# Two adaptive-norm layers: gated token mixing, differential paged attention, mixture of experts

A Trainium2 kernel in raw Bass, and a series of changes to it. Each change is traced through the code, then its result is given.

Each engine runs its own instruction stream, and semaphores, many of them counted by `Tally` objects, order the streams. The sync engine loads weights and paged keys and values into the six slots of `wring`, partly in `Fori` loops, and reuses a slot once `pj_done` or `keys_used` shows that its last reader has finished. The tensor engine writes `group` results to four `pj` banks, which the scalar engine evacuates, and `small` batches to two `tb` banks, which the vector engine takes with `batch()` and gives back with `empty`. The vector engine hands operands to the tensor engine through `op_ready`, and asks the scalar engine for functions through `act_in`, with replies on `act_out`. The gpsimd engine loads small inputs and the page table and stores some of the outputs.

## The inputs

The reference program's inputs, by name, type and shape:

~~~text
x_prompt: float32 [1, 256, 1024]
x_sample: float32 [8, 1, 1024]
cache_k: float32 [80, 128, 8, 2, 64]
cache_v: float32 [80, 128, 8, 128]
page_table: int32 [8, 8]
c_prompt: float32 [1, 1024]
c_sample: float32 [8, 1024]
ada_w: float32 [2, 1024, 6144]
ada_b: float32 [2, 6144]
ln_g: float32 [2, 2, 1024]
ln_b: float32 [2, 2, 1024]
a_w_in: float32 [1, 1024, 2048]
a_ln_g: float32 [1, 1024]
a_ln_b: float32 [1, 1024]
a_w_s: float32 [1, 8, 128, 128]
a_b_s: float32 [1, 8, 128]
a_w_out: float32 [1, 1024, 1024]
kv_w_k: float32 [1024, 1024]
kv_w_v: float32 [1024, 1024]
b_w_q: float32 [1, 1024, 1024]
b_lam_q1: float32 [1, 64]
b_lam_k1: float32 [1, 64]
b_lam_q2: float32 [1, 64]
b_lam_k2: float32 [1, 64]
b_subln_g: float32 [1, 128]
b_w_o: float32 [1, 1024, 1024]
router_w: float32 [1024, 16]
router_bias: float32 [16]
moe_w_gate: float32 [2, 16, 1024, 512]
moe_w_up: float32 [2, 16, 1024, 512]
moe_w_down: float32 [2, 16, 512, 1024]
~~~

## The kernel

This version passes the check below. Parts that the changes do not touch are left out, as marked.

~~~python
import math
from contextlib import ExitStack, contextmanager
import numpy as np
import concourse.bass as bass
from concourse import mybir
F32 = mybir.dt.float32
I32 = mybir.dt.int32
ALU = mybir.AluOpType
ACT = mybir.ActivationFunctionType
AX = mybir.AxisListType
P = 128
D = 1024
C = D // P
TP = 256
NB = 8
T = TP + NB
DEPTH = 2
NE = 16
EG = 4
FE = 512
FB = FE // P
H = 8
HD = 64
PAST = 1024
PAGE = 128
NPG = PAST // PAGE
POOLN = 80
ROT = HD // 4
ALPHA = (2 * DEPTH) ** 0.25
EPS = 1e-5
LAM_INIT = 0.8 - 0.6 * math.exp(-0.3 * 1)
NEG = -1e30
SLOTS = 6
TILE = 4096
NBANK = 4
NR = 1 + NB
K_ID, K_ROT, K_ONE, K_MEAN, K_MASK, K_COS, K_SIN = 0, 128, 256, 384, 512, 768, 768 + T
K_N = 768 + 2 * T
V_LNG, V_LNB, V_AG, V_AB, V_SUB, V_N = 0, 32, 64, 72, 80, 81
def constants():
# ... lines 41 to 43 left out
    for c in range(2):
        for i in range(half):
            a, b = c * HD + i, c * HD + half + i
            k[b, K_ROT + a] = -1.0
            k[a, K_ROT + b] = 1.0
    k[:, K_ONE:K_ONE + P] = 1.0
    k[:, K_MEAN:K_MEAN + P] = 1.0 / D
    k[:, K_MASK + P:K_MASK + 2 * P] = np.where(
# ... lines 52 to 56 left out
    for c in range(2):
        for r in range(2):
            a = c * HD + r * half
            k[a:a + half, K_COS:K_COS + T] = np.cos(ang)
            k[a:a + half, K_SIN:K_SIN + T] = np.sin(ang)
    return k
class Tally:
    def __init__(self, sem):
        self.sem, self.n, self.turn = sem, 0, None
    def add(self, k=1):
        self.n += k
        return self.value()
    def value(self, back=0):
        v = self.n - back
        return v if self.turn is None else self.turn + v
@contextmanager
def turns(eng, count, per):
    before = {t: t.n for t in per}
    with eng.Fori(0, count) as i:
        for t, k in per.items():
            t.turn = i * k
        yield i
    for t, k in per.items():
        assert t.n - before[t] == k, (t.sem, t.n - before[t], k)
        t.turn = None
        t.n = before[t] + k * count
def build(nc, a, o):
    with ExitStack() as ctx:
        def sb(name, shape, dt=F32):
            return ctx.enter_context(nc.sbuf_tensor(name, shape, dt))
        def sem(name):
            return ctx.enter_context(nc.semaphore(name))
        wring = sb("wring", [P, SLOTS, TILE])
        kst = sb("kst", [P, K_N])
        xT = sb("xT", [P, C, T])
        hT = sb("hT", [P, C, T])
# ... lines 93 to 109 left out
        mT = sb("mT", [P, 48, NR])
        rs = sb("rs", [P, T])
        epsc = sb("epsc", [P, 1])
        lgT = sb("lgT", [NE, T])
# ... lines 114 to 122 left out
        ptab = sb("ptab", [1, NB * NPG], I32)
        lamx = sb("lamx", [P, 4, HD])
        lams = sb("lams", [1, 5])
        nlam = sb("nlam", [P, 1])
# ... lines 127 to 145 left out
        upT = tokB[:, :, :].rearrange("p b n -> p (b n)")[:, 0:FB * T].rearrange("p (f t) -> p f t", f=FB)
        ident = kst[:, K_ID:K_ID + P]
        qbc = yT[:, :, :].rearrange("p c t -> p (c t)")[:, 0:2 * D].rearrange("p (b n) -> p b n", b=2)
        prod = sqT[:, :, :].rearrange("p c t -> p (c t)")[:, 0:2 * D]
        sS, sE = tokB[:, 0, :], tokB[:, 1, :]
        ksm = ws[:, :, :].rearrange("p g n -> p (g n)")
        osb = bsb[:, :, :].rearrange("p g n -> p (g n)")
        qtok = wsT[:, :, :].rearrange("p g n -> p (g n)")
        pj = [ctx.enter_context(nc.psum_tensor(f"pj{i}", [P, 512], F32)) for i in range(NBANK)]
        tb = [ctx.enter_context(nc.psum_tensor(f"tb{i}", [P, 512], F32)) for i in range(2)]
        st = [ctx.enter_context(nc.psum_tensor(f"st{i}", [P, T], F32)) for i in range(2)]
        consts_in, rows_in, x_in, small_in, table_in = (
            sem(n) for n in ("consts_in", "rows_in", "x_in", "small_in", "table_in"))
        slot_in = [sem(f"slot{i}_in") for i in range(SLOTS)]
        stored = {n: sem(f"{n}_stored") for n in ("cv", "kp", "ks", "vp", "vs", "yp", "ys")}
        pool_own = sem("pool_own")
        ws_masked = sem("ws_masked")
        c_silu = sem("c_silu")
        pj_done, pj_evac = sem("pj_done"), sem("pj_evac")
        tb_done, tb_evac = sem("tb_done"), sem("tb_evac")
        st_done = sem("st_done")
        dve_own = sem("dve_own")
        op_ready = sem("op_ready")
        act_in = sem("act_in")
        act_out = sem("act_out")
        sq_ready = sem("sq_ready")
        a_ready = sem("a_ready")
        acc_done = sem("acc_done")
        keys_used = sem("keys_used")
        at = {}
        block = ctx.enter_context(nc.Block())
        @block.tensor
        def _(pe):
            g, b, sd = Tally(pj_done), Tally(tb_done), Tally(st_done)
            op, an, sqn = Tally(op_ready), Tally(a_ready), Tally(sq_ready)
            loads = [0] * SLOTS
            banks = [0]
            def loaded(s, k=1, turn=0):
                loads[s] += 16 * k
                pe.wait_ge(slot_in[s], turn + loads[s])
            def operand():
                pe.wait_ge(op_ready, op.add())
            def squares():
                pe.wait_ge(sq_ready, sqn.add())
            def group(rows, n, pairs):
                k = banks[0]
                banks[0] += 1
                if k >= NBANK:
                    pe.wait_ge(pj_evac, g.value(NBANK - 1))
                out = pj[k % NBANK][0:rows, 0:n]
                for j, (lhsT, rhs) in enumerate(pairs):
                    m = pe.matmul(out, lhsT, rhs, start=(j == 0), stop=(j == len(pairs) - 1))
                m.then_inc(pj_done, 1)
                g.add()
            def small(parts):
                if b.n >= 2:
                    pe.wait_ge(tb_evac, b.value(1))
                bank = tb[b.n % 2]
                for (rows, c0, n), fn in parts:
                    m = fn(bank[0:rows, c0:c0 + n])
                m.then_inc(tb_done, 1)
                b.add()
            def emptied():
                pe.wait_ge(tb_evac, b.value())
            def tr(src, rows=P):
                return lambda dst: pe.transpose(dst, src, ident[0:rows, 0:rows])
            def mm(lhsT, rhs, start=True, stop=True):
                return lambda dst: pe.matmul(dst, lhsT, rhs, start=start, stop=stop)
            def project(s, src, turn=0):
                loaded(s, turn=turn)
                w = wring[:, s, :].rearrange("p (k n) -> p k n", n=512)
                for f in range(4):
                    group(P, T, [(w[:, k, f * P:(f + 1) * P], src[:, k, :]) for k in range(C)])
            def stat(src, which):
                for k in range(C):
                    m = pe.matmul(st[which][:, :], kst[:, K_MEAN:K_MEAN + P], src[:, k, :],
                                  start=(k == 0), stop=(k == C - 1))
                m.then_inc(st_done, 1)
                sd.add()
            def norm(src):
                stat(src, 0)
                squares()
                stat(sqT, 1)
            def to_tokens(src):
                for q in range(2):
                    small([((NB, c * P, P), tr(src[:, 4 * q + c, TP:T])) for c in range(4)])
                for j in range(2):
                    for q in range(2):
                        small([((P, c * P, P), tr(src[:, 4 * q + c, j * P:(j + 1) * P])) for c in range(4)])
            row_group = {}
            def ada_tile(l, n, s):
                loaded(s)
                w = wring[:, s, :].rearrange("p (k n) -> p k n", n=512)
                group(NR, 512, [(cT[:, k, :], w[:, k, :]) for k in range(C)])
                row_group[n] = g.n
            def ada_turn(l, n):
                pe.wait_ge(pj_evac, row_group[n])
                small([((P, 16 * c, NR), tr(mrow[:, n % 2, c * P:(c + 1) * P], NR)) for c in range(4)])
                at[f"turn{l}_{n}"] = b.n
            pe.wait_ge(consts_in, 16)
            pe.wait_ge(rows_in, 16 * 8)
            small([((P, 0, V_N), tr(vrow, V_N)), ((P, P, 96), tr(arow, 96))])
            pe.wait_ge(c_silu, 1)
            small([((P, 16 * c, NR), tr(crow[:, c * P:(c + 1) * P], NR)) for c in range(C)])
            pe.wait_ge(x_in, 32)
            for j in range(2):
                for q in range(2):
                    small([((P, c * P, P), tr(tokB[:, j, (4 * q + c) * P:(4 * q + c + 1) * P])) for c in range(4)])
            small([((P, 16 * c, NB), tr(tokA[0:NB, 2, c * P:(c + 1) * P], NB)) for c in range(C)])
            for n in range(12):
                ada_tile(0, n, n % SLOTS)
# ... lines 257 to 260 left out
            for q in range(2):
                small([((P, c * P, P), tr(ws[:, 4 * q + c, :])) for c in range(4)])
            operand()
            for n in range(4):
# ... lines 265 to 272 left out
            for q in range(4):
                small([((P, P * (2 * i + j), P), mm(tokA[:, j, (2 * q + i) * P:(2 * q + i + 1) * P], wsT[:, 2 * q + i, :]))
                       for i in range(2) for j in range(2)])
            operand()
# ... lines 277 to 281 left out
            def moe(l):
                operand()
                small([((NE, 0, T), mm(rw[:, k, :], hT[:, k, :], k == 0, k == C - 1)) for k in range(C)])
                emptied()
                small([((n, NE * j, NE), tr(lgT[:, j * P:j * P + n], NE)) for j, n in enumerate((P, P, NB))])
                operand()
                small([((NE, P * j, n), tr(lg[0:n, j, :], n)) for j, n in enumerate((P, P, NB))])
                emptied()
                for e in range(NE):
                    small([((P, 0, T), mm(ident[0:NE, e:e + 1].to_broadcast([NE, P]), lgT[:]))])
                at[f"moe{l}"] = g.n
                def step(s3, up, par, turn=0):
                    if up:
                        project(s3, hT, turn)
                        project(s3 + 1, hT, turn)
                    if par is not None:
                        loaded(s3 + 2, turn=turn)
                        pe.wait_ge(a_ready, an.add())
                        w = wring[:, s3 + 2, :].rearrange("p (k n) -> p k n", n=D)
                        for d in range(C):
                            group(P, T, [(w[:, k, d * P:(d + 1) * P], aT[:, par, k, :]) for k in range(FB)])
# ... lines 303 to 310 left out
                step(3, True, 0)
                step(0, False, 1)
                at[f"moe{l}_end"] = g.n
            moe(0)
            operand()
            norm(yT)
            operand()
            for s in (0, 1, 3, 4):
                project(s, xT)
            at["kv"] = g.n
            for n, s in enumerate((5, 2, 0, 1)):
                ada_tile(1, n, s)
                if n:
                    ada_turn(1, n - 1)
            ada_turn(1, 3)
            operand()
            for s in (3, 4):
                project(s, hT)
            at["q"] = g.n
            for src, ready in ((uT, at["kv"]), (cqT, at["q"])):
                pe.wait_ge(pj_evac, ready)
                for h in range(H):
                    small([((P, 0, T), mm(kst[:, K_ROT:K_ROT + P], src[:, h, :]))])
            operand()
            for q in range(2):
                small([((NB, c * P, P), tr(cqT[:, 4 * q + c, TP:T])) for c in range(4)])
            operand()
            for c in range(2):
                small([((P, 0, 64), mm(kst[HD * c:HD * (c + 1), K_ONE:K_ONE + P], rs[HD * c:HD * (c + 1), 0:64]))])
            operand()
            small([((P, 0, 1), mm(kst[0:1, K_ONE:K_ONE + P], lams[0:1, 4:5]))])
            to_tokens(uT)
            at["k_tok"] = b.n
            to_tokens(zT)
            at["v2_tok"] = b.n
            at["spread"] = g.n
            at["key_loads"] = list(loads)
            for s in range(NB):
                for n in range(2):
                    group(P, 512, [(ident[0:NB, s:s + 1].to_broadcast([NB, P]), qtok[0:NB, n * 512:(n + 1) * 512])])
                ada_tile(1, 4 + s, 4 + s % 2)
                if s:
                    ada_turn(1, 3 + s)
            ada_turn(1, 11)
            operand()
            small([((P, 0, P), tr(smx))])
            emptied()
            small([((1, 0, P), tr(scol[:]))])
            emptied()
            small([((P, 0, P), mm(kst[0:1, K_ONE:K_ONE + P], srow))])
            operand()
            small([((P, 0, P), mm(kst[:, K_ONE:K_ONE + P], smx))])
            for s in range(4):
                loads[s] += 64 * 4
            operand()
            at["values"] = g.n
            for h in range(H):
                seq = h
                for c in range(2):
                    small([((P, P * j, (j + 1) * P), mm(cqT[HD * c:HD * (c + 1), h, j * P:(j + 1) * P],
                                                        uT[HD * c:HD * (c + 1), h, 0:(j + 1) * P])) for j in range(2)])
                par = 2 * (seq % 2)
                for k in range(2):
                    loaded(par + k, 4)
                def values(n):
                    group(H, 512, [(sW[:, seq, p, :], wring[:, par + p // 4, (p % 4) * D + n * 512:(p % 4) * D + (n + 1) * 512])
                                   for p in range(NPG)])
                values(0)
                for j in range(2):
                    operand()
                    small([((P, P * t, P), tr(pex[:, j, 0, t * P:(t + 1) * P])) for t in range(j + 1)])
                values(1)
                for j in range(2):
                    pe.wait_ge(tb_evac, b.value(1))
                    small([((P, 0, P), mm(tokA[:, t, h * P:(h + 1) * P], pwT[:, j, t, :], t == 0, t == j))
                           for t in range(j + 1)])
                pe.wait_ge(pj_evac, g.n)
                small([((P, H * c, H), tr(osb[0:H, c * P:(c + 1) * P], H)) for c in range(C)])
                at[f"rows{h}"] = b.n
            squares()
            for h in range(H):
                small([((P, 0, T), mm(kst[:, K_ONE:K_ONE + P], sqT[:, h, :]))])
            at["rms"] = b.n
            operand()
# ... lines 395 to 407 left out
        def _(sp):
            free = [None] * SLOTS
            done = [0]
            def slot(s, n=512):
                return wring[:, s, :].rearrange("p (k n) -> p k n", n=n)
            def load(s, src, groups, n=512):
                if free[s]:
                    sp.wait_ge(*free[s])
                sp.dma_start(slot(s, n), src).then_inc(slot_in[s], 16)
                done[0] += groups
                free[s] = (pj_done, done[0])
            def columns(name, n, l=None):
                w = a[name] if l is None else a[name][l]
                return w.rearrange("(k p) n -> p k n", p=P)[:, :, n * 512:(n + 1) * 512]
            sp.dma_start(kst[:], a["consts"]).then_inc(consts_in, 16)
            sp.dma_start(crow[0:1, :], a["c_prompt"]).then_inc(rows_in, 16)
            sp.dma_start(crow[1:NR, :], a["c_sample"]).then_inc(rows_in, 16)
# ... lines 425 to 438 left out
            def moe_loads(l):
# ... lines 440 to 442 left out
                def step(s, e):
                    if e < NE:
                        load(s, gate[e], 4)
                        load(s + 1, up[e], 4)
                    if e > 0:
                        load(s + 2, down[e - 1], 8, D)
# ... lines 449 to 452 left out
                with sp.Fori(0, 6) as i:
                    for k in range(2):
                        s = 3 - 3 * k
                        e = i * 2 + (3 + k)
                        for slot_, src, n, used in ((s, gate[bass.ds(e, 1)], 512, 4), (s + 1, up[bass.ds(e, 1)], 512, 8),
                                                    (s + 2, down[bass.ds(e - 1, 1)], D, 16)):
                            sp.wait_ge(pj_done, i * 32 + (first + 16 * k + used))
                            sp.dma_start(slot(slot_, n), src.rearrange("a p k n -> p (a k) n")).then_inc(slot_in[slot_], 16)
                last = first + 16 * 13
                done[0] = last + 16
                for k, s in ((-1, 3), (0, 0)):
                    for j, used in enumerate((4, 8, 16)):
                        free[s + j] = (pj_done, last + 16 * k + used)
                step(3, 15)
                step(0, 16)
                assert done[0] == at[f"moe{l}_end"]
            moe_loads(0)
            for s, n in ((0, 0), (1, 1)):
                load(s, columns("kv_w_k", n), 4)
            for s, n in ((3, 0), (4, 1)):
                load(s, columns("kv_w_v", n), 4)
            for n, s in enumerate((5, 2, 0, 1)):
                load(s, columns("ada_w", n, 1), 1)
            for s, n in ((3, 0), (4, 1)):
                load(s, columns("b_w_q", n, 0), 4)
            assert done[0] == at["spread"]
            keys = a["cache_k"].rearrange("g p h c d -> g p (h c d)")
            vals = a["cache_v"].rearrange("g p h e -> g p (h e)")
            def pages(cache, seq, k, s):
                with sp.Fori(0, 4) as i:
                    page = sp.value_load(ptab[0:1, bass.ds(seq * NPG + 4 * k + i, 1)], min_val=0, max_val=POOLN - 1)
                    sp.dma_start(wring[:, s, bass.ds(i * D, D)],
                                 cache[bass.ds(page, 1)].rearrange("a p n -> p (a n)")).then_inc(slot_in[s], 16)
            sp.wait_ge(table_in, 16)
            spread = at["spread"]
            for seq in range(2):
                for k in range(2):
                    sp.wait_ge(*free[2 * seq + k])
                    pages(keys, seq, k, 2 * seq + k)
                sp.wait_ge(*free[4 + seq])
                sp.dma_start(slot(4 + seq), columns("ada_w", 4 + seq, 1)).then_inc(slot_in[4 + seq], 16)
            ada1 = a["ada_w"][1].rearrange("(k p) n -> p k n", p=P)
            with sp.Fori(0, 3) as t:
                for seq in range(2):
                    for k in range(2):
                        sp.wait_ge(keys_used, t * 4 + (2 * seq + k + 1))
                        pages(keys, t * 2 + (2 + seq), k, 2 * seq + k)
                    sp.wait_ge(pj_done, t * 6 + (spread + 3 * (seq + 1)))
                    sp.dma_start(slot(4 + seq), ada1[:, :, bass.ds(t * 1024 + (6 + seq) * 512, 512)]).then_inc(slot_in[4 + seq], 16)
            for seq in range(2):
                for k in range(2):
                    sp.wait_ge(keys_used, 12 + 2 * seq + k + 1)
                    pages(vals, seq, k, 2 * seq + k)
            for n in range(2):
                sp.wait_ge(pj_done, spread + 3 * (7 + n))
                sp.dma_start(slot(4 + n), columns("b_w_o", n, 0)).then_inc(slot_in[4 + n], 16)
            values = at["values"]
            with sp.Fori(0, 3) as t:
                for seq in range(2):
                    for k in range(2):
                        sp.wait_ge(pj_done, t * 4 + (values + 2 * (seq + 1)))
                        pages(vals, t * 2 + (2 + seq), k, 2 * seq + k)
            free[0] = free[1] = (pj_done, values + 14)
            free[2] = free[3] = (pj_done, values + 16)
            free[4] = (pj_done, values + 20)
            free[5] = (pj_done, values + 24)
            done[0] = values + 24
            moe_loads(1)
            sp.wait_ge(tb_evac, at["y_tok"])
            sp.dma_start(o["y_prompt"][0].rearrange("(j p) d -> p j d", p=P), tokA[:, 0:2, :]).then_inc(stored["yp"], 16)
            sp.dma_start(o["y_sample"].rearrange("b t d -> (b t) d"), tokA[0:NB, 2, :]).then_inc(stored["ys"], 16)
            for n in stored:
                sp.wait_ge(stored[n], 16)
        @block.gpsimd
        def _(pool):
            pool.dma_start(ptab[:], a["page_table"].rearrange("(o b) n -> o (b n)", o=1)).then_inc(table_in, 16)
            pool.dma_start(ws[:], a["a_w_s"][0].rearrange("g i j -> i g j")).then_inc(small_in, 16)
            pool.dma_start(bsb[:], a["a_b_s"].to_broadcast([P, 8, P])).then_inc(small_in, 16)
            pool.dma_start(ws00[:], a["a_w_s"][0:1, :, 0, 0].to_broadcast([P, 8]),
                           allow_slow_non_contiguous=True).then_inc(small_in, 16)
            pool.dma_start(rw[:], a["router_w"].rearrange("(k p) e -> p k e", p=P)).then_inc(small_in, 16)
            pool.dma_start(rbias[:], a["router_bias"].rearrange("(o e) -> o e", o=1).to_broadcast([P, NE])).then_inc(small_in, 16)
            for n, name in enumerate(("b_lam_q1", "b_lam_k1", "b_lam_q2", "b_lam_k2")):
                pool.dma_start(lamv[:, n, :], a[name]).then_inc(small_in, 16)
            pool.memset(epsc[:], EPS).then_inc(pool_own, 1)
            pool.iota(kint[:], pattern=[[-1, NE]], base=NE, channel_multiplier=0).then_inc(pool_own, 1)
            pool.wait_ge(pool_own, 2)
            pool.tensor_copy(kidx[:], kint[:]).then_inc(pool_own, 1)
            pool.wait_ge(small_in, 16 * 9)
            pool.affine_select(out=ws[:], in_=ws[:], compare_op=ALU.is_ge, fill=0.0, base=0,
                               pattern=[[0, 8], [-1, P]], channel_multiplier=1).then_inc(ws_masked, 1)
            pool.wait_ge(tb_evac, at["v_tok"])
            pool.dma_start(o["chunk_v_sample"].rearrange("l b t d -> (l b t) d"), tokA[0:NB, 2, :]).then_inc(stored["cv"], 16)
            pool.wait_ge(tb_evac, at["k_tok"])
            pool.dma_start(o["k_prompt"][0].rearrange("(j p) h c d -> p j (h c d)", p=P), tokB[:]).then_inc(stored["kp"], 16)
            pool.dma_start(o["k_sample"].rearrange("b t h c d -> (b t) (h c d)"), ksm[0:NB, :]).then_inc(stored["ks"], 16)
            pool.wait_ge(tb_evac, at["v2_tok"])
            pool.dma_start(o["v_prompt"][0].rearrange("(j p) h e -> p j (h e)", p=P), tokA[:, 0:2, :]).then_inc(stored["vp"], 16)
            pool.dma_start(o["v_sample"].rearrange("b t h e -> (b t) (h e)"), tokA[0:NB, 2, :]).then_inc(stored["vs"], 16)
        @block.scalar
        def _(act):
            g, inp, an, acc = Tally(pj_evac), Tally(act_in), Tally(a_ready), Tally(acc_done)
            banks = [0]
            def evac(dst, func=ACT.Copy, rows=P, n=T):
                bank = pj[banks[0] % NBANK]
                banks[0] += 1
                act.wait_ge(pj_done, g.add())
                act.activation(dst, bank[0:rows, 0:n], func).then_inc(pj_evac, 1)
            def answer(dst, src, func, **kw):
                act.wait_ge(act_in, inp.add())
                act.activation(dst, src, func, **kw).then_inc(act_out, 1)
            sd = Tally(st_done)
            def square(src):
                act.wait_ge(act_in, inp.add())
                act.activation(sqT[:], src, ACT.Square).then_inc(sq_ready, 1)
            def norm(src):
                square(src)
                act.wait_ge(st_done, sd.add(2))
                act.activation(rs[:], st[1][:, :], ACT.Sqrt, bias=epsc[:, 0:1]).then_inc(act_out, 1)
            def rows(l, n):
                if n >= 2:
                    act.wait_ge(tb_done, at[f"turn{l}_{n - 2}"])
                evac(mrow[:, n % 2, :], rows=NR, n=512)
# ... lines 576 to 588 left out
                def up(par, wait):
                    for f in range(FB):
                        evac(aT[:, par, f, :], ACT.Silu)
                    if wait:
                        act.wait_ge(a_ready, an.add())
                    for f in range(FB):
                        evac(upT[:, f, :])
                def down(wait):
                    if wait:
                        act.wait_ge(acc_done, acc.add())
                    for d in range(C):
                        evac(sqT[:, d, :])
# ... lines 601 to 624 left out
            for s in range(NB):
                if s >= 2:
                    act.wait_ge(keys_used, 2 * (s - 1))
                for n in range(2):
                    evac(qbc[:, s % 2, n * 512:(n + 1) * 512], n=512)
# ... lines 630 to 632 left out
            for h in range(H):
                for j in range(2):
                    n = (j + 1) * P
                    act.wait_ge(act_in, inp.add())
                    act.activation(pex[:, j, 0, 0:n], psc[:, j, 0, 0:n], ACT.Exp, bias=pst[:, j, 0:1],
                                   accum_out=pst[:, j, 2:3]).then_inc(act_out, 1)
# ... lines 639 to 654 left out
        def _(dve):
            own, tbe, op, inp, out = Tally(dve_own), Tally(tb_evac), Tally(op_ready), Tally(act_in), Tally(act_out)
            an, acc, gp = Tally(a_ready), Tally(acc_done), Tally(pj_evac)
            sd = Tally(st_done)
            def link(ins):
                ins.then_inc(dve_own, 1)
                dve.wait_ge(dve_own, own.add())
            def last_empty():
                dve.wait_ge(tb_evac, tbe.value())
            def batch():
                dve.wait_ge(tb_done, tbe.value() + 1)
                return tb[tbe.n % 2]
            def empty(ins):
                ins.then_inc(tb_evac, 1)
                tbe.add()
            def ready(ins):
                ins.then_inc(op_ready, 1)
                dve.wait_ge(op_ready, op.add())
            def ask(ins):
                ins.then_inc(act_in, 1)
                inp.add()
            def answered(n=1):
                dve.wait_ge(act_out, out.add(n))
            def mod_rows(l, n):
                bank = batch()[:, 0:64].rearrange("p (c r) -> p c r", r=16)[:, :, 0:NR]
                plus = 1.0 if (n // 2) % 3 else 0.0
                bias = adabT[:, 48 * l + 4 * n:48 * l + 4 * n + 4].unsqueeze(2).to_broadcast([P, 4, NR])
                empty(dve.scalar_tensor_tensor(mT[:, 4 * n:4 * n + 4, :], bank, plus, bias, ALU.add, ALU.add))
            def modulate(sh, sc):
                for c in range(C):
                    dve.tensor_scalar(hT[:, c, 0:TP], xT[:, c, 0:TP], mT[:, sc + c, 0:1], mT[:, sh + c, 0:1],
                                      ALU.mult, ALU.add)
                link(dve.tensor_tensor(hT[:, :, TP:T], xT[:, :, TP:T], mT[:, sc:sc + C, 1:NR], ALU.mult))
                ready(dve.tensor_tensor(hT[:, :, TP:T], hT[:, :, TP:T], mT[:, sh:sh + C, 1:NR], ALU.add))
            def residual(gate, groups):
                link(dve.tensor_scalar(xT[:], xT[:], ALPHA, None, ALU.mult))
                if groups:
                    dve.wait_ge(pj_evac, groups)
                for c in range(C):
                    dve.scalar_tensor_tensor(yT[:, c, 0:TP], yT[:, c, 0:TP], mT[:, gate + c, 0:1], xT[:, c, 0:TP],
                                             ALU.mult, ALU.add)
                link(dve.tensor_tensor(yT[:, :, TP:T], yT[:, :, TP:T], mT[:, gate:gate + C, 1:NR], ALU.mult))
                ready(dve.tensor_tensor(yT[:, :, TP:T], yT[:, :, TP:T], xT[:, :, TP:T], ALU.add))
            def across(x):
                return x.unsqueeze(1).to_broadcast([P, C, T])
            def norm(src, dst, g0, b0):
                dve.wait_ge(st_done, sd.add())
                ask(dve.tensor_tensor(src, src, across(st[0][:, :]), ALU.subtract))
                sd.add()
                answered()
                link(dve.reciprocal(rs[:], rs[:]))
                link(dve.tensor_tensor(src, src, across(rs[:]), ALU.mult))
                for c in range(C):
                    i = dve.tensor_scalar(dst[:, c, :], src[:, c, :], vT[:, g0 + c:g0 + c + 1], vT[:, b0 + c:b0 + c + 1],
                                          ALU.mult, ALU.add)
                return i
            def tokens(sample, prompt):
                for q in range(2):
                    empty(dve.tensor_copy(sample[0:NB, q * 512:(q + 1) * 512], batch()[0:NB, :]))
                for j in range(2):
                    for q in range(2):
                        empty(dve.tensor_copy(prompt[:, j, q * 512:(q + 1) * 512], batch()[:, :]))
# ... lines 717 to 735 left out
            for q in range(4):
# ... lines 737 to 740 left out
                dve.tensor_tensor(uT[:, 2 * q:2 * q + 2, 0:TP], uT[:, 2 * q:2 * q + 2, 0:TP], psc[:, q % 2, :, :], ALU.mult)
            mix = rs[:, 0:64].rearrange("p (c b) -> p c b", b=NB)
            link(dve.tensor_tensor(mix, zT[:, :, TP:T], ws00[:].unsqueeze(2).to_broadcast([P, C, NB]), ALU.mult))
            link(dve.tensor_tensor(mix, mix, bsb[:, :, 0:1].to_broadcast([P, C, NB]), ALU.add))
# ... lines 745 to 747 left out
            def reduce(dst, src, op):
                link(dve.tensor_reduce(dst, src, AX.X, op))
            def first_max(dst, src, keys, shape):
                reduce(one[:], src, ALU.max)
                link(dve.tensor_tensor(dst, src, one[:].to_broadcast(shape), ALU.is_equal))
                link(dve.tensor_tensor(dst, dst, keys, ALU.mult))
                reduce(one[:], dst, ALU.max)
                link(dve.tensor_tensor(dst, dst, one[:].to_broadcast(shape), ALU.is_equal))
            dve.wait_ge(pool_own, 3)
            def moe(l):
# ... lines 758 to 783 left out
                link(dve.tensor_tensor(s4, s4, pair[2][:].unsqueeze(3).to_broadcast([P, 3, EG, EG]), ALU.add))
                keys = kidx[:].unsqueeze(1).to_broadcast(full)
                first_max(top[0][:], sel[:], keys, full)
                link(dve.scalar_tensor_tensor(sel[:], top[0][:], 2 * NEG, sel[:], ALU.mult, ALU.add))
                first_max(top[1][:], sel[:], keys, full)
                link(dve.tensor_tensor(top[0][:], top[0][:], top[1][:], ALU.add))
                link(dve.tensor_tensor(score[:], score[:], top[0][:], ALU.mult))
# ... lines 791 to 799 left out
                def gated(par, e):
                    dve.wait_ge(pj_evac, gp.add(8))
                    link(dve.tensor_tensor(aT[:, par, :, :], aT[:, par, :, :], upT, ALU.mult))
                    dve.tensor_tensor(aT[:, par, :, :], aT[:, par, :, :], abT[:, bass.ds(e, 1), :].to_broadcast([P, FB, T]),
                                      ALU.mult).then_inc(a_ready, 1)
                    an.add()
                def added():
                    dve.wait_ge(pj_evac, gp.add(8))
                    dve.tensor_tensor(yT[:], yT[:], sqT[:], ALU.add).then_inc(acc_done, 1)
                    dve.wait_ge(acc_done, acc.add())
# ... lines 810 to 828 left out
            modulate(0, 8)
            cos = kst[:, K_COS:K_COS + T]
            sin = kst[:, K_SIN:K_SIN + T]
            for x in (uT, cqT[:]):
                for h in range(H):
# ... lines 834 to 841 left out
            for q in range(2):
                empty(dve.tensor_scalar(qtok[0:NB, q * 512:(q + 1) * 512], batch()[0:NB, :], HD ** -0.5, None, ALU.mult))
            ready(dve.tensor_tensor(rs[:, 0:64].rearrange("p (h b) -> p h b", b=NB), cqT[:, :, TP:T], uT[:, :, TP:T], ALU.mult))
            for c in range(2):
                empty(dve.tensor_scalar(snew[:].rearrange("p b (h c) -> p c h b", c=2)[:, c],
                                        batch()[:, 0:64].rearrange("p (h b) -> p h b", b=NB), HD ** -0.5, None, ALU.mult))
            lv = lamv.rearrange("o (a b) d -> o a b d", b=2)
            link(dve.tensor_tensor(lv[:, :, 0, :], lv[:, :, 0, :], lv[:, :, 1, :], ALU.mult))
# ... lines 850 to 859 left out
            for s in range(NB):
                dve.wait_ge(pj_evac, at["spread"] + 3 * s + 2)
                for k in range(2):
                    slot = 2 * (s % 2) + k
                    dve.wait_ge(slot_in[slot], at["key_loads"][slot] + 64 * (s // 2 + 1))
                    for q in range(2):
                        two = [P, 2, D]
                        link(dve.tensor_tensor(prod.rearrange("p (g n) -> p g n", g=2),
                                               wring[:, slot, q * 2 * D:(q + 1) * 2 * D].rearrange("p (g n) -> p g n", g=2),
                                               qbc[:, s % 2:s % 2 + 1, :].to_broadcast(two), ALU.mult))
                        c0 = s * 128 + (4 * k + 2 * q) * 16
                        i = dve.tensor_reduce(sS[:, c0:c0 + 32], prod.rearrange("p (x d) -> p x d", d=HD), AX.X, ALU.add)
                        if q == 0:
                            link(i)
                    i.then_inc(keys_used, 1)
                    dve.wait_ge(keys_used, 2 * s + k + 1)
                mod_rows(1, 4 + s)
            last_empty()
            by_page = sS.rearrange("p (b g x) -> p b x g", b=NB, g=NPG)
            m3 = smx.rearrange("p (b x) -> p b x", b=NB)
            ready(dve.tensor_reduce(m3, by_page, AX.X, ALU.max))
            empty(dve.tensor_reduce(scol[:], batch()[:, 0:P], AX.X, ALU.max))
            empty(dve.tensor_copy(srow, batch()[0:1, 0:P]))
            empty(dve.tensor_tensor(m3, batch()[:, 0:P].rearrange("p (b x) -> p b x", b=NB), snew[:], ALU.max))
            last_empty()
            e4 = sE.rearrange("p (b g x) -> p b g x", b=NB, g=NPG)
            wide = [P, NB, NPG, 16]
            ask(dve.tensor_tensor(e4, sS.rearrange("p (b g x) -> p b g x", b=NB, g=NPG),
                                  m3.unsqueeze(2).to_broadcast(wide), ALU.subtract))
            ask(dve.tensor_tensor(snew[:], snew[:], m3, ALU.subtract))
            dve.wait_ge(act_in, inp.value())
            answered()
            ready(dve.tensor_reduce(m3, sE.rearrange("p (b g x) -> p b x g", b=NB, g=NPG), AX.X, ALU.add))
            answered()
            empty(dve.tensor_tensor(m3, batch()[:, 0:P].rearrange("p (b x) -> p b x", b=NB), snew[:], ALU.add))
            last_empty()
            link(dve.reciprocal(smx, smx))
            odd = smx.rearrange("p (x c) -> p x c", c=2)[:, :, 1:2]
            link(dve.tensor_scalar(odd, odd, nlam[:, 0:1], None, ALU.mult))
            dve.tensor_tensor(e4, e4, m3.unsqueeze(2).to_broadcast(wide), ALU.mult)
            link(dve.tensor_tensor(snew[:], snew[:], m3, ALU.mult))
            e5 = sE.rearrange("p (b x c) -> p b x c", b=NB, c=2)
            dve.tensor_tensor(sW.rearrange("p b g h -> p b (g h)"), e5[:, :, :, 0], e5[:, :, :, 1], ALU.add)
            n4 = snew[:].rearrange("p b (h c) -> p b h c", c=2)
            ready(dve.tensor_tensor(wnew, n4[:, :, :, 0], n4[:, :, :, 1], ALU.add))
            for h in range(H):
                for c in range(2):
                    bank = batch()
                    for j in range(2):
                        n = (j + 1) * P
                        i = dve.scalar_tensor_tensor(psc[:, j, c, 0:n], bank[:, P * j:P * j + n], HD ** -0.5,
                                                     kst[:, K_MASK + (1 - j) * P:K_MASK + 2 * P], ALU.mult, ALU.add)
                    empty(i)
                last_empty()
                for j in range(2):
                    n = (j + 1) * P
                    ask(dve.tensor_reduce(pst[:, j, 0:2].unsqueeze(2), psc[:, j, :, 0:n], AX.X, ALU.max, negate=True))
                for j in range(2):
# ... lines 918 to 928 left out
                empty(dve.tensor_copy(hT[:, :, TP + h:TP + h + 1], batch()[:, 0:(H + 1) * (H - 1) + 1:H + 1].unsqueeze(2)))
            mix = rs[:, 0:64].rearrange("p (h b) -> p h b", b=NB)
            link(dve.tensor_tensor(mix, zT[:, :, TP:T], wnew.rearrange("p b h -> p h b"), ALU.mult))
            ask(dve.tensor_tensor(hT[:, :, TP:T], hT[:, :, TP:T], mix, ALU.add))
# ... lines 933 to 945 left out
_OUTS = [("y_prompt", (1, TP, D)), ("y_sample", (NB, 1, D)), ("k_prompt", (1, TP, H, 2, HD)),
         ("v_prompt", (1, TP, H, P)), ("k_sample", (NB, 1, H, 2, HD)), ("v_sample", (NB, 1, H, P)),
         ("chunk_v_sample", (1, NB, 1, D))]
def kernel(**inputs):
    import concourse.bacc as bacc
    from concourse.bass_utils import run_bass_kernel_spmd
    nc = bacc.Bacc("TRN2", target_bir_lowering=False, num_devices=1)
    arrays = {f"in_{n}": np.ascontiguousarray(v) for n, v in inputs.items()}
    arrays["in_consts"] = constants()
    ins = {n[3:]: nc.dram_tensor(n, v.shape, mybir.dt.from_np(v.dtype), kind="ExternalInput").ap()
           for n, v in arrays.items()}
    outs = {n: nc.dram_tensor(f"out_{n}", s, F32, kind="ExternalOutput").ap() for n, s in _OUTS}
    build(nc, ins, outs)
    r = run_bass_kernel_spmd(nc, [arrays], core_ids=[0])
    return tuple(r.results[0][f"out_{n}"] for n, _ in _OUTS)
~~~

## The check

Each version is built for the chip and then run in the instruction-level simulator with its race detector on. The run must end, and the outputs must be finite and agree with the reference within bounds. A version can fail by a data race (a PSUM bank conflict among them), a semaphore race, a deadlock, NaN or inf, wrong values, a read of memory that it has not written, or a refusal by the build. The simulator fills memory that was never written with NaN and refuses most reads of bytes that still belong to an earlier tile.

## Change 1, to the kernel above

~~~diff
--- before.py
+++ after.py
@@ -478,31 +478,29 @@
             assert done[0] == at["spread"]
             keys = a["cache_k"].rearrange("g p h c d -> g p (h c d)")
             vals = a["cache_v"].rearrange("g p h e -> g p (h e)")
-            def pages(cache, seq, k, s):
+            def pages(cache, seq, k, s, sem_, value):
                 with sp.Fori(0, 4) as i:
                     page = sp.value_load(ptab[0:1, bass.ds(seq * NPG + 4 * k + i, 1)], min_val=0, max_val=POOLN - 1)
+                    sp.wait_ge(sem_, value)
                     sp.dma_start(wring[:, s, bass.ds(i * D, D)],
                                  cache[bass.ds(page, 1)].rearrange("a p n -> p (a n)")).then_inc(slot_in[s], 16)
             sp.wait_ge(table_in, 16)
             spread = at["spread"]
             for seq in range(2):
                 for k in range(2):
-                    sp.wait_ge(*free[2 * seq + k])
-                    pages(keys, seq, k, 2 * seq + k)
+                    pages(keys, seq, k, 2 * seq + k, *free[2 * seq + k])
                 sp.wait_ge(*free[4 + seq])
                 sp.dma_start(slot(4 + seq), columns("ada_w", 4 + seq, 1)).then_inc(slot_in[4 + seq], 16)
             ada1 = a["ada_w"][1].rearrange("(k p) n -> p k n", p=P)
             with sp.Fori(0, 3) as t:
                 for seq in range(2):
                     for k in range(2):
-                        sp.wait_ge(keys_used, t * 4 + (2 * seq + k + 1))
-                        pages(keys, t * 2 + (2 + seq), k, 2 * seq + k)
+                        pages(keys, t * 2 + (2 + seq), k, 2 * seq + k, keys_used, t * 4 + (2 * seq + k + 1))
                     sp.wait_ge(pj_done, t * 6 + (spread + 3 * (seq + 1)))
                     sp.dma_start(slot(4 + seq), ada1[:, :, bass.ds(t * 1024 + (6 + seq) * 512, 512)]).then_inc(slot_in[4 + seq], 16)
             for seq in range(2):
                 for k in range(2):
-                    sp.wait_ge(keys_used, 12 + 2 * seq + k + 1)
-                    pages(vals, seq, k, 2 * seq + k)
+                    pages(vals, seq, k, 2 * seq + k, keys_used, 12 + 2 * seq + k + 1)
             for n in range(2):
                 sp.wait_ge(pj_done, spread + 3 * (7 + n))
                 sp.dma_start(slot(4 + n), columns("b_w_o", n, 0)).then_inc(slot_in[4 + n], 16)
@@ -510,8 +508,7 @@
             with sp.Fori(0, 3) as t:
                 for seq in range(2):
                     for k in range(2):
-                        sp.wait_ge(pj_done, t * 4 + (values + 2 * (seq + 1)))
-                        pages(vals, t * 2 + (2 + seq), k, 2 * seq + k)
+                        pages(vals, t * 2 + (2 + seq), k, 2 * seq + k, pj_done, t * 4 + (values + 2 * (seq + 1)))
             free[0] = free[1] = (pj_done, values + 14)
             free[2] = free[3] = (pj_done, values + 16)
             free[4] = (pj_done, values + 20)
~~~

The change moves the wait that frees a `wring` slot into `pages`, so that it runs after each `value_load` and ahead of each of the four page DMAs. Two things are to be checked: whether every page DMA is still preceded by a wait on the semaphore and value that free its slot, inside the nested `Fori` too, and whether `table_in` alone covers each `value_load` of `ptab`.

The first four calls pass `*free[2 * seq + k]`, the same `pj_done` pairs that the removed lines waited for. In the `t` loop, keys of sequence 2t + 2 + seq replace those of 2t + seq. The vector engine raises `keys_used` once per (s, k), on a `tensor_reduce` issued after `link` has waited for the multiply that reads `wring`; that half is done at 2(2t + seq) + k + 1, which is `t * 4 + (2 * seq + k + 1)`. The first value pages wait for 13 to 16, and the later ones for two `pj` groups per head. Each wait stands inside the inner `Fori`, ahead of its `dma_start`, where `t` keeps its value, as the `ptab` index already requires. `then_inc` only raises these counts, so the three repeats find them still met, and all four DMAs are covered.

One gpsimd DMA fills the 64 entries of `ptab` and adds the full 16 to `table_in`. `sp.wait_ge(table_in, 16)` precedes the first call in the same stream, and the index reaches 56 + 4 + 3 = 63. A `value_load` reads `ptab`, not `wring`, so it needs no slot wait.

Verdict: it passes the check.

Result: the version passed the check.

## Change 2, to the kernel above

~~~diff
--- before.py
+++ after.py
@@ -335,8 +335,7 @@
             for q in range(2):
                 small([((NB, c * P, P), tr(cqT[:, 4 * q + c, TP:T])) for c in range(4)])
             operand()
-            for c in range(2):
-                small([((P, 0, 64), mm(kst[HD * c:HD * (c + 1), K_ONE:K_ONE + P], rs[HD * c:HD * (c + 1), 0:64]))])
+            small([((P, 64 * c, 64), mm(kst[HD * c:HD * (c + 1), K_ONE:K_ONE + P], rs[HD * c:HD * (c + 1), 0:64])) for c in range(2)])
             operand()
             small([((P, 0, 1), mm(kst[0:1, K_ONE:K_ONE + P], lams[0:1, 4:5]))])
             to_tokens(uT)
~~~

The change merges two `small` calls on `rs` into one, which writes the two products to columns 0 to 63 and 64 to 127 of a single `tb` bank. Two things are to be checked: whether the `tb_done` increments match the `batch()` and `empty` calls of the vector loop that fills `snew`, and whether each `batch()[:, 0:64]` there reads the product for its own `c`.

The merged `small` attaches `m.then_inc(tb_done, 1)` to its last product only, so `tb_done` rises by 1. The loop that fills `snew` still calls `batch()` and `empty` twice. Its second `batch()` needs the increment of the `lams` product, which stands behind an `operand()` that the vector stream answers only past this loop: the counts do not match. That `batch()` also selects `tb[tbe.n % 2]`, the other bank, while the product for `c = 1` lies in columns 64 to 127 of the first.

A third place is reached sooner. The operands in `kst` and `rs` start at partition 0 for `c = 0` and at 64 for `c = 1`, so the two matmuls use different row tiles of the array. Both write 128 partitions of one bank, 64 fp32 columns each, with no wait between them. The Trainium skill's page "PSUM — Partial Sum Buffer" says that software must order such writes, and that 4 columns or more raise a collision error. Both matmuls issue before `tb_done` rises, so this collision comes before the unmatched wait.

Verdict: it fails with a data race.

Result: the version failed with a data race.

~~~text
PsumBankConflict: PSUM bank conflict (core 0): PE WRITE(tb0) and the earlier PE WRITE(tb0) both use PSUM bank 4, partitions 0-31, and nothing orders them: the earlier instruction is PE instruction #2297 and engine PE is only synchronized with PE instructions through #2296. PSUM collision: two Tensor Engine matmuls from different row tiles (stationary operands at SBUF partitions 0 and 64, tiling mode 64x128) write the same PSUM bank quadrant (partitions 0-127 and 0-127) without ordering. The PE array runs different row tiles of one tiling mode concurrently; on trn2 this is NRT error 1004 (PSUM_COLLISION) at 4 or more fp32 columns per matmul and silently wrong sums at 1-2 columns. Order the two with a semaphore wait, or put them on different banks. (neuron-cc's scheduler fences such pairs, in a pass concourse does not run; Tile serializes the accesses to each PSUM bank.)
[cut]
~~~

## Change 3, to the kernel above

~~~diff
--- before.py
+++ after.py
@@ -887,7 +887,6 @@
             ask(dve.tensor_tensor(e4, sS.rearrange("p (b g x) -> p b g x", b=NB, g=NPG),
                                   m3.unsqueeze(2).to_broadcast(wide), ALU.subtract))
             ask(dve.tensor_tensor(snew[:], snew[:], m3, ALU.subtract))
-            dve.wait_ge(act_in, inp.value())
             answered()
             ready(dve.tensor_reduce(m3, sE.rearrange("p (b g x) -> p b x g", b=NB, g=NPG), AX.X, ALU.add))
             answered()
~~~

The change removes the vector engine's wait on `act_in` between the two `ask` subtractions and the first `answered()`. Two things are to be checked: whether the subtraction into `snew` has finished reading `m3` before the `tensor_reduce` overwrites `m3`, and whether the `act_out` count that `answered()` waits for means that `sE` holds its exponentials.

`ask(dve.tensor_tensor(snew[:], snew[:], m3, ALU.subtract))` reads `m3`, and the `tensor_reduce` two lines on writes all of it. Between them stands only `answered()`, which waits for one more `act_out`. In `answer`, each call waits for one more `act_in` and then gives one `act_out`. Two `ask` calls give two counts, and the first count, from the subtraction into `e4`, is enough to release the first answer. The second `answered()` comes after the `tensor_reduce`. So nothing awaited shows that the subtraction into `snew` has finished. Queue order does not supply this: the Trainium skill's page "VectorE: DVE Perf Modes" calls the gap between two ops no data-visibility fence.

For `sE`, the increment is attached to the activation itself, and `out.add(n)` is untouched, so that count means what it meant before the diff.

The write to `m3` is therefore unordered against a read of the same bytes. The stale data that the page measures are reads after writes; for a write by one op after a read by another it reports no damage, so what is broken is the ordering that the race detector demands.

Verdict: it fails with a data race.

Result: the version failed with a data race.

~~~text
RaceCondition: Single-core race (core 0)
WRITE(lamx) without proper synchronization with prior op READ(lamx) which is DVE instruction #357, but this WRITE is only synchronized with DVE instructions through #356.
Prior Instruction I-5951 : DVE TensorTensor out=[dt.float32@snew_set:[[128, 128], [1, 128]]] in=[dt.float32@snew_set:[[128, 128], [1, 128]], dt.float32@lamx_set+128:[[256, 128], [1, 128]]] op=AluOpType.subtract  update:S[act_in]++1
Current Instruction I-5953 : DVE TensorReduce wait:S[act_out]>=6 out=[dt.float32@lamx_set+128:[[256, 128], [1, 128]]] in=[dt.float32@tokB_set+1024:[[2048, 128], [128, 8], [1, 16], [16, 8]]] op=AluOpType.add axis=AxisListType.X  update:S[op_ready]++1
~~~
